# A change to a kernel

A Trainium2 kernel in Tile. Each change is traced through the code before it is run; then its result is given, and at the end why.

## The inputs

From the reference program:

~~~python
D_MODEL = 1024
BATCH = 1
SEQ = 512
DEPTH = 1
HG_HEADS = 4
HG_DK = 128
HG_DV = 128
HG_WIDTH = HG_HEADS * HG_DK
HG_CHUNK = 64
DA_HEADS = 4
DA_HEAD = 64
DA_VDIM = 2 * DA_HEAD
DA_QK_WIDTH = DA_HEADS * 2 * DA_HEAD
DA_WIDTH = DA_HEADS * DA_VDIM
Q_BLOCK = 128
ROPE_THETA = 10000.0
N_GROUPS = 4
EXPERTS_PER_GROUP = 8
N_EXPERTS = N_GROUPS * EXPERTS_PER_GROUP
TOP_K = 2
D_FF_EXPERT = 512
MOE_BLOCK = 128
EPS = 1e-6
IN_COLS = 4 * HG_WIDTH + 2 * DA_QK_WIDTH + DA_WIDTH + 2 * D_MODEL
N_MEM = 256
RMS_EPS = 1e-6
RW_HEADS = 8
RW_HEAD_DIM = 64
RW_WIDTH = RW_HEADS * RW_HEAD_DIM
RW_DECAY_LORA = 64
RW_AAA_LORA = 64
RW_GATE_LORA = 128
RW_GN_EPS = 64e-5
DSA_HEADS = 8
DSA_HEAD_DIM = 64
DSA_WIDTH = DSA_HEADS * DSA_HEAD_DIM
DSA_KV_RANK = 128
IDX_HEADS = 4
IDX_DIM = 64
IDX_TOPK_MAX = 256
X_HEADS = 4
X_HEAD_DIM = 256
X_WIDTH = X_HEADS * X_HEAD_DIM
N_EXPERTS_2 = N_GROUPS * EXPERTS_PER_GROUP
TOP_K_INNER = 2
D_EXPERT = 512
MOE_BLOCK_2 = 256
RW_COLS = sum(RW_SIZES)
def setup_inputs(seed=0):
    out = dict(first_inputs(seed))
    for name, value in second_inputs(seed + 1).items():
        if name != "x":
            out[name + "_2"] = value
    return out
def setup_inputs(seed=0):
    import zlib
    import numpy as np
    out = dict(_drawn_inputs(seed))
    spreads = {}
    factors = {'rw_w2_2': 5.525,
     'rw_a0_2': 3.102,
     'rw_k_k_2': 4.039,
     'rw_k_a_2': 3.235,
     'rw_ln_w_2': 3.67,
     'rw_ln_b_2': 5.35,
     'kv_norm_2': 5.374,
     'b_gate_2': 8.0,
     'norm_cross_2': 6.153,
     'norm_mem_2': 7.185,
     'b_router_g_2': 50.6,
     'b_router_e_2': 31.152,
     'norm_final_2': 7.755,
     'norm_ffn_2': 8.0}
    for name, (base, spread) in spreads.items():
        noise = np.random.default_rng([zlib.crc32(name.encode()), seed]).standard_normal(out[name].shape)
        drawn = base * np.exp(spread * noise) if base else spread * noise
        out[name] = jnp.asarray(drawn.astype(out[name].dtype))
    for name, factor in factors.items():
        out[name] = (out[name] * factor).astype(out[name].dtype)
    return out
~~~

## The kernel

This version passes the check below. Parts that the changes do not touch are left out, as marked.

~~~python
from contextlib import ExitStack
import itertools
import math
import numpy as np
import concourse.bass as bass
import concourse.tile as tile
from concourse import mybir
import concourse._compat as _compat
def _quiet(msg, *args, **kwargs):
    pass
_compat.warn_once_per_call_stack = _quiet
_compat.log.warn_once_per_call_stack = _quiet
try:
    bass.log.warn_once_per_call_stack = _quiet
except Exception:
    pass
F32 = mybir.dt.float32
F32R = mybir.dt.float32r
BF = mybir.dt.bfloat16
I32 = mybir.dt.int32
U32 = mybir.dt.uint32
AF = mybir.ActivationFunctionType
ALU = mybir.AluOpType
AX = mybir.AxisListType
PSUM = bass.MemoryType.PSUM
T = 512
# ... lines 27 to 34 stand in the diff
    return [_slots(w, k, n) for n in n_list for k in range(0, w.shape[0] // 128, 4)]
def _blocks256(w, n_list):
    n = w.shape[0] // 128
    a = [w[:, c:c + 256].reshape(n, 128, 256).transpose(1, 0, 2).reshape(128, n * 256)
         for m in n_list for c in (m, m + 256)]
    return a if n == 8 else [np.concatenate(a[i:i + 2], axis=1) for i in range(0, len(a), 2)]
def _cols(v):
    return v.reshape(-1, 128).T
def _router(g, wg, we, bg, be):
    w = np.concatenate([g[wg][0], g[we][0]], axis=1)
    w = np.ascontiguousarray(w.reshape(8, 128, 36).transpose(1, 0, 2).reshape(128, 288))
    return w, np.concatenate([g[bg][0], g[be][0]]).reshape(1, 36)
def _experts(w1, w3, w2):
    out = np.empty((32, 6, 128, 4, 512), np.float32)
    for j, w in enumerate((w1, w3)):
        out[:, 2 * j:2 * j + 2] = w.reshape(32, 2, 4, 128, 512).transpose(0, 1, 3, 2, 4)
    out[:, 4:6] = w2.reshape(32, 4, 128, 2, 512).transpose(0, 3, 2, 1, 4)
    return out.reshape(32, 6, 128, 2048)
def halves(w, a, b):
    return [w[j][:, h * 1024:(h + 1) * 1024] for j in range(a, b) for h in range(2)]
class Pack:
    def __init__(self):
        self.parts, self.at, self.n = [], {}, 0
    def add(self, name, a):
        self.at[name] = (self.n, a.shape[1])
        self.n += a.shape[1]
        self.parts.append(a)
    def array(self):
        return np.ascontiguousarray(np.concatenate(self.parts, axis=1), dtype=np.float32)
def prep(inp):
# ... lines 65 to 88 left out
    misc = np.concatenate([w[:, 1536:1792], w[:, 2432:2688]], axis=1)
    s = _blocks(misc, [0])
    ck = np.concatenate([w[:, 2688:2756], np.zeros((D, 60), np.float32), w[:, 2304:2432]], axis=1)
# ... lines 92 to 111 left out
    A["lora"] = np.concatenate([g["rw_w2_2"][0], g["rw_a2_2"][0]], axis=0)
    A["g2"] = np.ascontiguousarray(g["rw_g2_2"][0])
    wuk = g["w_uk_2"][0].transpose(1, 2, 0).reshape(4, 128, 128).transpose(1, 0, 2).reshape(128, 512)
    A["wukv"] = np.ascontiguousarray(np.concatenate([wuk, g["w_uv_2"][0].reshape(128, 512)], axis=1))
# ... lines 116 to 120 left out
    rope = np.concatenate([cs, cs, -sn, sn], axis=1)
# ... lines 122 to 129 left out
    cm.add("iota", np.tile(np.arange(256, dtype=np.float32)[None], (128, 1)))
    cm.add("tri", (i[:, None] < i[None, :]).astype(np.float32))
    cm.add("pidx", i[:, None].astype(np.float32))
    cm.add("m64", np.tile(64.0 * np.arange(1, 8, dtype=np.float32)[None], (128, 1)))
# ... lines 134 to 137 left out
    m = np.concatenate([i64[None, :] > i64[:, None], i64[None, :] >= i64[:, None]], axis=1).astype(np.float32)
# ... lines 139 to 142 left out
class Net:
    def __init__(self, tc, ins, out, at, dump=None):
        self.tc, self.nc, self.I, self.out, self.at = tc, tc.nc, ins, out, at
        self.dump = dump or {}
        self.es = ExitStack()
        self.pinned, self.late, self.moe_pool = False, None, None
        self.todo, self.ready, self.cur = [], [], []
        self.banks("a0", "a1", "a2", "a3")
    def d(self, name, ap):
        if name in self.dump:
            self.nc.gpsimd.dma_start(self.dump[name], ap)
    def split(self, hi, lo, src, scale=None, lo_eng=None):
        self.nc.scalar.activation(hi, src, AF.Copy)
        (lo_eng or self.nc.vector).tensor_sub(lo, src, hi.bitcast(F32))
    def mm3(self, out, l, r, start, stop):
        mm = self.mm
# ... lines 159 to 168 stand in the diff
        self.ps = es.enter_context(tc.tile_pool(name="ps", bufs=1, space=PSUM))
        P = self.P
        self.acc = P.tile([128, 4, D], F32, name="acc")
        n = sum(v[1] for v in self.at["consts"].values())
        self.cst = P.tile([128, n], F32, name="cst")
        self.dram = es.enter_context(tc.tile_pool(name="dram", bufs=1, space=bass.MemoryType.DRAM))
        self.eps = P.tile([128, 1], F32, name="eps")
        nc.vector.memset(self.eps, 1e-6)
    def c(self, name):
        o, n = self.at["consts"][name]
        return self.cst[:, o:o + n]
    def reset(self, t):
        self.nc.gpsimd.memset(t, 1.0)
        self.nc.gpsimd.memset(t[:, 0:512:64], 0.0)
        return t
    def col(self, t, table, name):
        o, n = self.at[table][name]
        return t[:, o:o + n]
    def bank(self, tag, shape=(128, 512), bufs=1, dt=F32):
        if tag == "a":
            self.nbank = (self.nbank + 1) % len(self.bset)
            tag, bufs = self.bset[self.nbank], 1
        return self.ps.tile(list(shape), dt, name="ps_" + tag, tag=tag, bufs=bufs)
    def banks(self, *tags):
        self.bset, self.nbank = tags, -1
# ... lines 194 to 196 left out
        nc.scalar.activation(out if junk is None else junk, x, AF.Square, accum_out=ss[:, 0:1])
# ... lines 198 to 221 left out
    def _norm_tp(self, xs, gain, hi, lo):
        nc = self.nc
        w = len(xs) * 128
        for k0 in (0, 4):
            banks = [self.bank("a") for _ in range(4)]
            for t, x in enumerate(xs):
                for k, b in enumerate(banks, k0):
                    nc.tensor.transpose(b[:, t * 128:(t + 1) * 128], x[:, k * 128:(k + 1) * 128], self.c("ident"))
            for k, b in enumerate(banks, k0):
# ... lines 231 to 249 left out
    def wslot(self, src, pool, tag="wslot"):
        n = src.shape[1] // 512
        t = pool.tile([128, n, 512], F32, name="wslot", tag=tag)
        self.nc.sync.dma_start(t, src.rearrange("p (k n) -> p k n", k=n))
        return t
    def plan(self, items, first, turn):
        assert not self.todo
        self.todo, self.where = list(items), itertools.chain(first, itertools.cycle(turn))
    def ahead(self, n):
        while self.todo and len(self.ready) < n:
            pool, tag = next(self.where)
            pool = {"late": self.late, "moe": self.moe_pool}.get(pool, pool)
            self.ready.append(self.wslot(self.todo.pop(0), pool, tag))
    def next(self):
        self.ahead(1)
        return self.ready.pop(0)
    def row(self):
# ... lines 267 to 269 left out
        return self.cur.pop(0)
    def dense(self, *a, **k):
        for _ in self.dense_steps(*a, **k):
            pass
    def dense_steps(self, nk, act, mode, evac, wk, split_bufs=4, nt=4, pre="d", pool=()):
        nc = self.nc
        banks = [self.bank(pre + str(j)) for j in range(4 if mode == "T" else nt)]
        for k in range(nk):
# ... lines 278 to 283 left out
            ah, al = [a[k] if isinstance(a, list) else a[:, k, :] for a in act]
            for j, b in enumerate(banks):
                c = slice(j * 128, (j + 1) * 128)
# ... lines 287 to 291 left out
        for j, b in enumerate(banks):
            evac(j, b)
    def dense256(self, nk, act, evac, wk, split_bufs, tags):
        banks = [self.bank(t) for t in tags]
        for k in range(nk):
# ... lines 297 to 302 left out
            for j, b in enumerate(banks):
                c = slice((k % 2) * 256 + j * 128, (k % 2) * 256 + j * 128 + 128)
                self.mm3(b, (wh[:, c], wl[:, c]), (act[0][:, k, :], act[1][:, k, :]), k == 0, k == nk - 1)
        for j, b in enumerate(banks):
            evac(j, b)
    def dense1(self, rings, late):
        tc, nc, I = self.tc, self.nc, self.I
        es = ExitStack()
        A = es.enter_context(tc.tile_pool(name="d1a", bufs=1))
        ex = ExitStack()
        B = ex.enter_context(tc.tile_pool(name="d1b", bufs=1, side="right"))
        wk = es.enter_context(tc.tile_pool(name="d1w", bufs=1))
        self.plan(halves(I["wd1"], 0, 27), [], [(es.enter_context(tc.tile_pool(name="ring1", bufs=2)), "wslot")])
# ... lines 316 to 318 left out
        big = lambda tag, shape=(128, 4, 512), dt=F32: B.tile(list(shape), dt, name=tag, tag=tag)
# ... lines 320 to 367 left out
        for i in range(2):
            nc.gpsimd.tensor_mul(cc[:, :, i, :], rope[:, :, 0:64], g4[:, 0, i][:, None, :].broadcast_to([128, 4, 64]))
            nc.gpsimd.tensor_mul(sx[:, :, i, :], rope[:, :, 64:128], g4[:, 1, i][:, None, :].broadcast_to([128, 4, 64]))
# ... lines 371 to 374 left out
        nc.vector.reduce_sum(lm[:, 0:2], lt, axis=AX.X)
# ... lines 376 to 399 left out
        for t in range(4):
            sq = k4([128, 1024])
            nc.gpsimd.tensor_mul(sq, raw[:, t, :], raw[:, t, :])
            nc.vector.reduce_sum(ss[:, t], sq.rearrange("p (i h d) -> p i h d", i=2, h=8), axis=AX.X)
# ... lines 404 to 406 left out
        for t in range(4):
            nv = raw[:, t, :].rearrange("p (i h d) -> p i h d", i=2, h=8)
            nc.vector.tensor_mul(nv, nv, rr[:, t][:, :, :, None].broadcast_to([128, 2, 8, 64]))
            a = k4([128, 2, 8, 64])
            bt = k4([128, 2, 8, 64])
            for i in range(2):
                nc.vector.tensor_mul(a[:, i], nv[:, i], cc[:, t, i][:, None, :].broadcast_to([128, 8, 64]))
                for s in range(2):
                    d0 = slice(s * 32, s * 32 + 32)
                    d1 = slice(32 - s * 32, 64 - s * 32)
                    nc.gpsimd.tensor_mul(bt[:, i, :, d0], nv[:, i, :, d1],
                                         sx[:, t, i, d0][:, None, :].broadcast_to([128, 8, 32]))
# ... lines 419 to 425 left out
        for h in range(4):
            vh = dv[:, :, h * 128:(h + 1) * 128]
            aT = B.tile([128, 4, 512], F32, name="aT", bufs=2)
            for i in range(4):
                n = (i + 1) * 128
                qs = slice(i * 128, n)
                st = wk.tile([128, 8], F32, name="da_st", bufs=4)
                ps = []
                for m in range(2):
                    r = slice(m * 64, (m + 1) * 64)
# ... lines 436 to 438 left out
                    nc.vector.reduce_max(st[:, m:m + 1], b[:, :n], axis=AX.X)
# ... lines 440 to 443 left out
                    ps.append(pe)
# ... lines 445 to 448 left out
                b = self.bank("a2")
# ... lines 450 to 452 left out
            b = self.bank("a2")
# ... lines 454 to 456 left out
        self.banks("a0", "a1", "a2")
# ... lines 458 to 479 left out
        self.banks("a3")
# ... lines 481 to 496 left out
        for h in range(4):
# ... lines 498 to 501 left out
            nc.vector.tensor_tensor(v4(dr), bh, bh[:, :, 31:32].broadcast_to([128, 8, 64]), op=ALU.subtract)
            nc.vector.tensor_tensor(v4(de), bh, bh[:, :, 63:64].broadcast_to([128, 8, 64]), op=ALU.subtract)
# ... lines 504 to 515 left out
        S = B.tile([128, 4, 128], F32, name="hgS", bufs=2)
        nc.vector.memset(S, 0.0)
        for m in range(4):
            tok = slice(m * 128, (m + 1) * 128)
            b = self.bank("a", (128, 4, 64))
            for h in range(4):
                for p in range(2):
                    c = slice(m * 128 + p * 64, m * 128 + p * 64 + 64)
                    nc.tensor.matmul(b[p * 64:(p + 1) * 64, h, :], krel[:, h, c], qrel[:, h, c], start=True, stop=True)
            sc = k2([128, 4, 64])
            nc.vector.tensor_mul(sc, b, self.c("inc64")[:, None, :].broadcast_to([128, 4, 64]))
# ... lines 527 to 531 left out
            for p in range(2):
                r = slice(p * 64, (p + 1) * 64)
                c = slice(m * 128 + p * 64, m * 128 + p * 64 + 64)
                So = S
                if 2 * m + p < 7:
# ... lines 537 to 539 left out
                    S = B.tile([128, 4, 128], F32, name="hgS", bufs=2)
# ... lines 541 to 596 left out
        ex.close()
# ... lines 598 to 607 left out
    def route_load(self, pool, wr_d, br_d, gain_d):
# ... lines 609 to 621 left out
        nc.vector.tensor_tensor(self.wr, self.wr, self.gain[:, :, None].broadcast_to([128, 8, 36]), op=ALU.mult)
    def warm(self, tag, n, x):
        b = self.bank(tag, (128, 64))
        for _ in range(n):
            self.nc.tensor.matmul(b, self.oneb, x[:, 0:64], start=True, stop=True)
    def route_half(self, i, tmp):
        nc = self.nc
        if i == 0:
            self.lps = self.bank("a3", (128, 4, 36))
            self.banks("a0", "a1", "a2")
        if i:
            xl = self.late.tile([128, 4, 512], F32, name="xl", tag="xg")
# ... lines 634 to 658 left out
    def moe(self, W, ring, memory=False):
        tc, nc = self.tc, self.nc
        es = ExitStack()
        L = es.enter_context(tc.tile_pool(name="moe", bufs=1))
        self.moe_pool = es.enter_context(tc.tile_pool(name="ringm", bufs=NM))
        acc, cm, br, rs, lps, gain = self.acc, self.cm, self.br, self.rs, self.lps, self.gain
        cget = lambda nm: self.col(cm, "constsm", nm)
        ident, iota, pidx = self.c("ident"), cget("iota"), cget("pidx")
# ... lines 667 to 671 left out
        xgs = lambda: self.late.tile([128, 8, 256], F32, name="xg", tag="xg")
# ... lines 673 to 699 left out
        nc.vector.tensor_tensor(ge, iota[:, None, 0:4].broadcast_to([128, 4, 4]),
                                mf[:, :, 0:1].broadcast_to([128, 4, 4]), op=ALU.is_equal)
        nc.vector.tensor_scalar(ge, ge, -1.0, 1.0e30, op0=ALU.add, op1=ALU.mult)
        em = L.tile([128, 4, 32], F32, name="em")
        nc.vector.tensor_tensor(em.rearrange("p t (g e) -> p t g e", g=4),
                                lg[:, :, 4:36].rearrange("p t (g e) -> p t g e", g=4),
                                ge[:, :, :, None].broadcast_to([128, 4, 4, 8]), op=ALU.add)
# ... lines 707 to 711 left out
        nc.vector.tensor_tensor(M, iota[:, None, None, 0:32].broadcast_to([128, 4, 2, 32]),
                                mf[:, :, 0:2][:, :, :, None].broadcast_to([128, 4, 2, 32]), op=ALU.is_equal)
        C = L.tile([128, 4, 32], BF, name="C")
        nc.vector.tensor_add(C, M[:, :, 0, :], M[:, :, 1, :])
        rps = self.bank("d2", (128, 5, 32))
# ... lines 717 to 724 left out
        nc.vector.tensor_tensor(mt, M, rps[:, 0:4, None, :].broadcast_to([128, 4, 2, 32]), op=ALU.mult)
        rk = L.tile([128, 3, 4, 2], F32, name="rk")
        nc.vector.reduce_sum(rk[:, 0], mt, axis=AX.X)
        m64 = cget("m64")
        q7 = L.tile([128, 8, 7], F32, name="q7")
        nc.vector.tensor_tensor(q7, rk[:, 0].rearrange("p t j -> p (t j)")[:, :, None].broadcast_to([128, 8, 7]),
                                m64[:, None, :].broadcast_to([128, 8, 7]), op=ALU.is_ge)
        nc.vector.reduce_sum(rk[:, 1].rearrange("p t j -> p (t j)"), q7, axis=AX.X)
        key = L.tile([128, 4, 2], F32, name="key")
        nc.vector.scalar_tensor_tensor(key, mf[:, :, 0:2], 64.0, rk[:, 0], op0=ALU.mult, op1=ALU.add)
        nc.vector.scalar_tensor_tensor(key, rk[:, 1], 1984.0, key, op0=ALU.mult, op1=ALU.add)
        cnt = L.tile([128, 32], F32, name="cnt")
        nc.vector.tensor_copy(cnt, rps[:, 4, :])
        G = L.tile([128, 4, 2], F32, name="G")
        gm = L.tile([128, 4, 32, 2], F32R, name="gm")
        def weights():
            g2 = L.tile([128, 4, 4], F32, name="ge2")
            nc.vector.tensor_tensor(g2, lg[:, :, 0:4], mv[:, 0, :, 0:1].broadcast_to([128, 4, 4]), op=ALU.subtract)
            nc.scalar.activation(g2, g2, AF.Exp)
            gw = L.tile([128, 8, 4], F32, name="gw")
            nc.vector.reduce_sum(gw[:, 0, :], g2, axis=AX.X)
            nc.vector.reciprocal(gw[:, 1, :], gw[:, 0, :])
            nc.vector.tensor_sub(gw[:, 2, :], mv[:, 1, :, 1], mv[:, 1, :, 0])
            nc.scalar.activation(gw[:, 3, :], gw[:, 2, :], AF.Exp)
            nc.vector.tensor_scalar(gw[:, 4, :], gw[:, 3, :], 1.0, None, op0=ALU.add)
            nc.vector.reciprocal(gw[:, 5, :], gw[:, 4, :])
            nc.vector.tensor_mul(G[:, :, 0], gw[:, 1, :], gw[:, 5, :])
            nc.vector.tensor_mul(G[:, :, 1], G[:, :, 0], gw[:, 3, :])
            nc.vector.tensor_tensor(mt, M, G[:, :, :, None].broadcast_to([128, 4, 2, 32]), op=ALU.mult)
            nc.vector.tensor_add(M[:, :, 0, :], mt[:, :, 0, :], mt[:, :, 1, :])
# ... lines 755 to 761 stand in the diff
                                         start=(t == 0 and i == 0), stop=(t == 3 and i == 1))
                if k % 2:
                    nc.scalar.activation(xg[:, k, :n], b[:, :n], AF.Copy, scale=gain[:, k:k + 1])
                else:
                    nc.vector.tensor_scalar(xg[:, k, :n], b[:, :n], gain[:, k:k + 1], None, op0=ALU.mult)
        def scat(sid):
            S = L.tile([128, 512], F32R, name="S")
# ... lines 769 to 775 stand in the diff
                b = self.bank("d%d" % j)
                for k in range(8):
                    if first and j == 0:
                        first(k)
                    for e, w in enumerate(halves):
                        r = slice(e * m, e * m + m)
                        nc.tensor.matmul(b[r, :], xg[:, k, c0 + e * m:c0 + e * m + m], w(2 * j + k // 4)[:, k % 4, :],
# ... lines 783 to 788 stand in the diff
            b = self.bank("d2", (128, 4, 128))
            for f in range(4):
# ... lines 791 to 800 stand in the diff
                        nc.tensor.matmul(b[r, :], hT[:, f, r], w(4 + n)[:, f, :], start=(f == 0), stop=(f == 3))
                c = slice(n * 512, (n + 1) * 512)
# ... lines 803 to 812 stand in the diff
        def extra():
            sid = L.tile([128, 1], F32, name="x_sid")
            nc.vector.memset(sid, -1.0)
            n = nc.values_load(exi[0:1, 16:17], min_val=0, max_val=15)
            with tc.For_i(0, n):
                e = nc.values_load(exi[0:1, 0:1], min_val=0, max_val=31)
                io = L.tile([128, 128], F32, name="x_io", tag="s1")
                nc.vector.memset(io, -1.0)
                nc.vector.tensor_scalar(io[:, 0:64], iota[:, 0:64], xt[:, 1, 0:1], None, op0=ALU.add)
# ... lines 822 to 828 stand in the diff
                                                   op0=ALU.is_equal, op1=ALU.add)
                    for j in range(2):
                        nc.vector.tensor_scalar(og[:, j, :], io, key[:, t, j:j + 1], G[:, t, j:j + 1],
                                                op0=ALU.is_equal, op1=ALU.mult)
                    nc.vector.tensor_add(og[:, 0, :], og[:, 0, :], og[:, 1, :])
                    nc.tensor.matmul(bg, og[:, 0, :], onec, start=(t == 0), stop=(t == 3))
                gc = L.tile([128, 1], F32, name="gc", bufs=4)
                nc.vector.tensor_copy(gc, bg[:, 0:1])
                xg = xgs()
                gather(oh, 128, xg)
                ws = {}
                def w(i):
                    if i not in ws:
                        ws[i] = self.wslot(W[e, i], ring)
                    return ws[i]
                ffn(xg, 0, [w], lambda: (gc, scat(sid)))
                nc.vector.tensor_copy(xt[:, 2, 0:15], xt[:, 1, 1:16])
                nc.vector.tensor_copy(xt[:, 1, 0:15], xt[:, 2, 0:15])
                nc.vector.tensor_copy(xt[:, 3, 0:15], xt[:, 0, 1:16])
                nc.vector.tensor_copy(xt[:, 0, 0:15], xt[:, 3, 0:15])
                nc.vector.tensor_copy(exi[:, 0:15], xt[:, 3, 0:15])
        def keys_values():
            m32 = xgs()
            nc.scalar.dma_start(m32, self.memd)
            mm = [yys().rearrange("p i (k n) -> p i k n", k=4) for _ in range(2)]
            mh, ml = [m[:, 0] for m in mm], [m[:, 1] for m in mm]
            for g in range(2):
                for q in range(2):
                    c = slice(2 * q, 2 * q + 2)
                    self.split(mh[g][:, c, :], ml[g][:, c, :], m32[:, 4 * g + 2 * q:4 * g + 2 * q + 2, :])
            self.kvd = self.dram.tile([2, 2, 128, 4, 256], F32, name="kvd")
            wo = L.tile([128, 4, 256], F32R, name="oh")
            for v in range(2):
                for i in range(2):
                    banks = [self.bank("a") for _ in range(2)]
                    for k in range(8):
                        raw = self.row()
                        if k % 2:
                            wh, wl = wo[:, 0:2, :].rearrange("p t n -> p (t n)"), wo[:, 2:4, :].rearrange("p t n -> p (t n)")
                        else:
                            wh = L.tile([128, 512], F32R, name="S")
                            wl = L.tile([128, 512], F32R, name="s1")
                        with tc.high_priority():
                            self.split(wh, wl, raw)
                        ah, al = mh[k // 4][:, k % 4, :], ml[k // 4][:, k % 4, :]
                        for j in range(2 if v else 4):
                            c = slice(j * 128, (j + 1) * 128)
                            if v:
                                out, l, r = banks[j], (ah[:, c], al[:, c]), (wh, wl)
                            else:
                                out, l, r = banks[j // 2][:, (j % 2) * 256:(j % 2) * 256 + 256], (wh[:, c], wl[:, c]), (ah, al)
                            first = k == 0 and (v == 1 or j % 2 == 0)
                            nc.tensor.matmul(out, l[0], r[0], start=first, stop=False, skip_group_check=True)
                            nc.tensor.matmul(out, l[0], r[1], start=False, stop=False, skip_group_check=True)
                            nc.tensor.matmul(out, l[1], r[0], start=False, stop=k == 7, skip_group_check=True)
                    o = m32[:, 4 * i:4 * i + 4, :]
                    for j in range(2):
                        nc.scalar.activation(o[:, 2 * j:2 * j + 2, :].rearrange("p k n -> p (k n)"), banks[j], AF.Copy)
# ... lines 887 to 952 stand in the diff
            ws = {}
            def half(e):
                def w(i):
                    while (i, e) not in ws:
                        n = len(ws)
# ... lines 958 to 964 stand in the diff
        return [W[2 * p + e, i] for p in range(16) for i in range(6) for e in range(2)]
    def dense2(self):
        tc, nc, I = self.tc, self.nc, self.I
        es = ExitStack()
        A = es.enter_context(tc.tile_pool(name="d2a", bufs=1))
        wk = es.enter_context(tc.tile_pool(name="d2w", bufs=1))
        self.plan(halves(I["wd2"], 0, 27), [], [(es.enter_context(tc.tile_pool(name="ring2", bufs=2)), "wslot")])
        k2 = lambda shape, dt=F32: wk.tile(shape, dt, name="k2", bufs=4)
        k3 = lambda shape, dt=F32: wk.tile(shape, dt, name="k3", bufs=3)
        big = lambda tag, shape=(128, 4, 512), dt=F32: A.tile(list(shape), dt, name=tag, tag=tag)
        dense = lambda nk, act, mode, evac, pre="d", pool=(): self.dense(nk, act, mode, evac, wk, split_bufs=3, pre=pre, pool=pool)
        ident = self.c("ident")
        n = sum(v[1] for v in self.at["cols2"].values())
        cols = A.tile([128, n], F32, name="cols2")
        nc.scalar.dma_start(cols, I["cols2"])
# ... lines 980 to 1017 left out
        xg = A.tile([128, 512], F32, name="xg")
        def ev_misc(j, b):
            if j < 2:
                shifted((xw, xg)[j], b, 12 + j)
# ... lines 1022 to 1040 left out
        nc.scalar.activation(xg, xg, AF.Tanh, scale=0.5)
# ... lines 1042 to 1045 left out
        for p in range(4):
            pc = slice(p * 128, (p + 1) * 128)
# ... lines 1048 to 1075 left out
        def gram(Gx, ms, s, x):
            w = (x.stop - x.start) * 64
            y = slice(x.start * 64, x.stop * 64)
            n = len(ms)
            bs = [self.bank("a", (128, n, 4, w)) for _ in range(2)]
            for i, m in enumerate(ms):
                for q in range(4):
                    for hp in range(2):
                        r = slice(hp * 64, hp * 64 + 64)
                        for u in range(2):
                            c = 2 * m + u
                            nc.tensor.matmul(bs[hp][u * 64:u * 64 + 64, i, q, :], BK[r, q, c, s, :],
                                             AR[r, q, c, x, :].rearrange("p s n -> p (s n)"), start=True, stop=True)
            for hp in range(2):
                gv = Gx[:, ms[0]:ms[0] + n].rearrange("p m (q e) n -> p m q e n", e=2)[:, :, :, hp, y]
                nc.vector.tensor_tensor(gv, bs[hp], mgram[:, None, None, y].broadcast_to([128, n, 4, w]), op=ALU.mult)
        for m in (0, 2):
            gram(GB, (m, m + 1), 0, slice(0, 1))
# ... lines 1094 to 1104 left out
        for u in range(31):
# ... lines 1106 to 1108 left out
            nc.vector.tensor_tensor(tv, Lsy[:, u, u + 1:32, None].broadcast_to(sh),
                                    Xs[:, 0, u, None, 0:u + 1].broadcast_to(sh), op=ALU.mult)
# ... lines 1111 to 1117 left out
        nc.vector.tensor_scalar(xg, xg, 0.5, 0.5, op0=ALU.mult, op1=ALU.add)
        for p in range(4):
            pc = slice(p * 128, (p + 1) * 128)
# ... lines 1121 to 1132 left out
        for m in range(4):
            gram(GK, (m,), 1, slice(0, 2))
        for m in (0, 2):
            gram(GB, (m, m + 1), 0, slice(1, 2))
        BKt = [big("r"), big("k")]
        for p in range(4):
            for s in range(2):
                sp = k2([128, 512])
                nc.vector.tensor_tensor(v4(sp), BK[:, p, :, s, :], Pc[:, p, :, None].broadcast_to([128, 8, 64]), op=ALU.mult)
# ... lines 1142 to 1155 left out
        b = self.bank("d2")
# ... lines 1157 to 1159 left out
        b = self.bank("d3", (128, 4, 4))
# ... lines 1161 to 1186 left out
        for i in range(1, 4):
            n = (i + 1) * 128
            sc = scs[i]
            for h in range(4):
                r = slice((h % 2) * 64, (h % 2) * 64 + 64)
# ... lines 1192 to 1200 left out
        def select():
            for i in range(1, 4):
# ... lines 1203 to 1206 left out
                for _ in range(16):
# ... lines 1208 to 1210 left out
                nc.vector.tensor_scalar(bias[:, bo[i]:bo[i] + n], sc[:, :n], -2.0e38, NEG, op0=ALU.is_gt, op1=ALU.mult)
# ... lines 1212 to 1224 left out
        for m in range(4):
            for u in range(2):
                lo, up = slice(u * 64, u * 64 + 32), slice(u * 64 + 32, u * 64 + 64)
# ... lines 1228 to 1245 left out
        def some(it, n):
            for _ in range(n):
                next(it, None)
        S = big("S", (128, 2, 4, 128))
        nc.gpsimd.memset(S, 0.0)
        self.pinned = True
        for c in range(8):
            m, u = divmod(c, 2)
            r = slice(u * 64, u * 64 + 64)
            So, Sn = S[:, c % 2], S[:, 1 - c % 2]
            b = self.bank("a", (128, 8, 64))
            for h in range(8):
                self.mm(b[r, h, :], GK[r, m, h, 0:64], Vt[r, m, h * 64:(h + 1) * 64], start=(h == 0), stop=False,
                                 skip_group_check=True)
            if c:
                for q in range(4):
                    self.mm(b[r, 2 * q:2 * q + 2, :].rearrange("p h n -> p (h n)"), AR[:, q, c, 0, :], So[:, q, :],
# ... lines 1263 to 1267 left out
            for h in range(8):
                self.mm(b[r, h, :], Z[r, m, h, :], R[r, h, :], start=True, stop=True)
# ... lines 1270 to 1272 left out
            bs = self.bank("a", (128, 4, 64))
            if c < 7:
                if c:
                    for e in range(2):
                        x = slice(e * 64, e * 64 + 64)
                        nc.gpsimd.tensor_tensor(Sn[x, :, x], So[x, :, x], Pc[x, :, c:c + 1].broadcast_to([64, 4, 64]),
                                                op=ALU.mult)
                for h in range(8):
                    o = bs[(h % 2) * 64:(h % 2) * 64 + 64, h // 2, :]
                    self.mm(o, BKt[1][r, m, h * 64:(h + 1) * 64], Vt[r, m, h * 64:(h + 1) * 64],
                                     start=(h < 2), stop=False, skip_group_check=True)
                for h in range(8):
                    o = bs[(h % 2) * 64:(h % 2) * 64 + 64, h // 2, :]
                    self.mm(o, BKt[0][r, m, h * 64:(h + 1) * 64], U[r, h, :], start=False, stop=False,
                                     skip_group_check=True)
                for e in range(2):
                    x = slice(e * 64, e * 64 + 64)
# ... lines 1290 to 1296 stand in the diff
                self.mm(o, Vt[r, m, h * 64:(h + 1) * 64], GK[r, m, h, 64:128], start=(h < 2), stop=False,
                                 skip_group_check=True)
                self.mm(o, U[r, h, :], GB[r, m, h, 64:128], start=False, stop=False, skip_group_check=True)
            if c:
                for q in range(4):
                    self.mm(yp[:, q, :], So[:, q, :], AR[:, q, c, 1, :], start=False, stop=False,
                                     skip_group_check=True)
            nc.scalar.activation(AR[:, :, c, 1, :], yp, AF.Copy)
            some(others, 1)
            some(select, 4)
        self.pinned = False
        for _ in select:
            pass
        g2w = big("Vt", (128, 512))
        nc.scalar.dma_start(g2w, I["g2"])
# ... lines 1312 to 1326 left out
        for p in range(4):
# ... lines 1328 to 1333 left out
            nc.tensor.matmul(b, g2w[:, p * 128:(p + 1) * 128], xg, start=True, stop=True)
# ... lines 1335 to 1337 left out
        for _ in others:
            pass
        def latent(h):
            r = slice((h % 2) * 64, (h % 2) * 64 + 64)
            b = self.bank(("d2", "a3")[h % 2])
# ... lines 1343 to 1349 left out
        for h in range(8):
            ql = qn
            pT = pTs[:, h % 2]
            bo_ = self.bank("d3")
            for i in range(4):
                n = (i + 1) * 128
                qs = slice(i * 128, n)
                b = self.bank(("d0", "d1", "a2")[turn % 3])
# ... lines 1358 to 1360 left out
                nc.vector.reduce_max(st[:, 0:1], b[:, :n], axis=AX.X)
# ... lines 1362 to 1366 left out
                b = self.bank(("d2", "a3")[turn % 2])
# ... lines 1368 to 1375 left out
            r = slice((h % 2) * 64, (h % 2) * 64 + 64)
            ol = k3([128, 512])
            nc.scalar.activation(ol, bo_, AF.Copy)
            b = self.bank("d2")
# ... lines 1380 to 1383 left out
        for i in range(2, 4):
            for x in range(2):
                self.dense256(8, hT, lambda j, b: ev_g(i, 2 * x + j, b), wk, 3, ("a0", "a1"))
        for i in range(2):
            for x in range(2):
# ... lines 1389 to 1391 left out
                self.dense256(4, ya, ev_a, wk, 3, ("a0", "a1"))
# ... lines 1393 to 1413 left out
    def cross(self, rings, late):
        tc, nc, I = self.tc, self.nc, self.I
# ... lines 1416 to 1418 left out
        ex = ExitStack()
        B = ex.enter_context(tc.tile_pool(name="xb", bufs=1, side="right"))
# ... lines 1421 to 1440 left out
        for i in range(2):
            self.dense(8, hT, "T", lambda j, b: nc.scalar.activation(qx[:, 4 * i + j, :], b, AF.Copy), A, split_bufs=3)
            oT.append(A.tile([128, 2, 4, 512], F32R, name="oT%d" % i, tag="hT0" if i else "oT"))
            for h in range(2 * i, 2 * i + 2):
                pT = B.tile([128, 2, 512], F32, name="xpT", bufs=2)
                for g in range(2):
                    b = self.bank("a0", (128, 2, 256))
# ... lines 1448 to 1452 left out
                    nc.vector.reduce_max(st[:, 0, :], b, axis=AX.X)
# ... lines 1454 to 1459 left out
                    nc.vector.tensor_tensor(pe, pe, st[:, 3, :, None].broadcast_to([128, 2, 256]), op=ALU.mult)
                    b = self.bank("a1", (128, 2, 256))
# ... lines 1462 to 1472 left out
        ex.close()
# ... lines 1474 to 1483 left out
        tc, nc, I = self.tc, self.nc, self.I
# ... lines 1485 to 1499 left out
def net(tc, I, out, at, dump=None):
    N = Net(tc, I, out, at, dump)
    N.persistent()
    def rings(es, n, table, name, first, mid=[]):
        pre = es.enter_context(tc.tile_pool(name="route", bufs=1, side="right"))
# ... lines 1505 to 1509 left out
        k = len(first)
        z, yy, xg, m = ("late", "wslot"), ("late", "yy"), ("late", "xg"), ("moe", "wslot")
        seq = [x] * 2 + [y] * NRING
        if k == 3:
            seq += [yy] * 2 + [z] * 2 + [x] * 2 + [y] + [xg] + [m] * NM
            turn = [y] * (NRING - 1) + [z] * 2 + [x] * 2 + [y] + [m] * NM
        else:
            seq += [z] * 2 + [x] * 2 + [y] + [yy] * 2 + [y] * 5 + [xg] + [m] * NM
            turn = [y] + [z] * 2 + [x] * 2 + [y] * (NRING - 1) + [m] * NM
        N.plan(first + w[:12 * KVP] + mid + w[12 * KVP:], seq, turn)
        r.append(x[0])
    def late(es):
        N.late = es.enter_context(tc.tile_pool(name="late", bufs=2, side="right"))
    es, r = ExitStack(), []
    N.dense1(lambda first: rings(es, 1, "cols1", "norm_moe", first, [I["wd2"][j] for j in range(27, 35)]),
             lambda: late(es))
    N.d("x1", N.acc)
    N.moe(I["wm1"], r.pop(), True)
    es.close()
    N.banks("a0", "a1", "a2", "a3")
# ... lines 1530 to 1533 left out
    N.cross(lambda first: rings(es, 2, "cols2", "norm_ffn_2", first), lambda: late(es))
    N.d("h2", N.acc)
    N.moe(I["wm2"], r.pop())
# ... lines 1537 to 1542 left out
def kernel(**inputs):
# ... lines 1544 to 1546 left out
    at = A.pop("_at")
    nc = _bacc.Bacc("TRN2", target_bir_lowering=False, num_devices=1)
    I = {}
# ... lines 1550 to 1553 left out
        I[name] = nc.dram_tensor("in_%s_dram" % name, a.shape, mybir.dt.from_np(a.dtype), kind="ExternalInput").ap()
# ... lines 1555 to 1559 left out
~~~

## The check

Each version is built for the chip and then run in the instruction-level simulator with its race detector on. The run must end, and the outputs must be finite and agree with the reference within bounds. A version can fail by a data race, a semaphore race, a deadlock, NaN or inf, wrong values, a read of memory that it has not written, or a refusal by the build. The simulator fills memory that was never written with NaN and refuses most reads of bytes that still belong to an earlier tile. Tile gives a tile its slot at its first write; tiles of one tag take their slots in the order in which the code first writes them, while other ready work may be reordered; a deadlock over slots is found when the kernel is built.

## Change 1, to the kernel above

~~~diff
--- before.py
+++ after.py
@@ -27,8 +27,8 @@
 D = 1024
 NEG = -1.0e30
 NRING = 7
-KVP = 9
-NM = 1
+KVP = 8
+NM = 2
 def _slots(w, k0, n0):
     return w[k0 * 128:(k0 + 4) * 128, n0:n0 + 512].reshape(4, 128, 512).transpose(1, 0, 2).reshape(128, 2048)
 def _blocks(w, n_list):
@@ -159,10 +159,11 @@
         mm(out, l[0], r[0], start=start, stop=False)
         mm(out, l[0], r[1], start=False, stop=False)
         mm(out, l[1], r[0], start=False, stop=stop)
-    def mm(self, *a, **k):
-        i = self.nc.tensor.matmul(*a, **k)
+    def pin(self, i):
         if self.pinned:
             self.tc.keep_in_program_order(i)
+    def mm(self, *a, **k):
+        self.pin(self.nc.tensor.matmul(*a, **k))
     def persistent(self):
         tc, nc, es = self.tc, self.nc, self.es
         self.P = es.enter_context(tc.tile_pool(name="persist", bufs=1))
@@ -755,7 +756,7 @@
             self.split(gm[:, :, :, 0], gm[:, :, :, 1], M[:, :, 0, :])
         def gather(oh, n, xg, ks=range(8)):
             for k in ks:
-                b = self.bank("a", bufs=4)
+                b = self.bank(("d3", "a3")[k % 2])
                 for t in range(4):
                     for i in range(2):
                         nc.tensor.matmul(b[:, :n], xs[i][:, t, k * 128:(k + 1) * 128], oh[:, t, :n],
@@ -769,7 +770,7 @@
             nc.vector.tensor_scalar(S, krow[:, 0, :], sid, None, op0=ALU.is_equal)
             nc.vector.scalar_tensor_tensor(S, krow[:, 1, :], sid, S.bitcast(F32), op0=ALU.is_equal, op1=ALU.add)
             return S
-        def ffn(xg, c0, halves, rest, first=None):
+        def ffn(xg, c0, halves, rest, first=None, fill=lambda n: None):
             m = 128 // len(halves)
             hb = []
             for j in range(2):
@@ -783,6 +784,7 @@
                                          start=(k == 0), stop=(k == 7))
                 hb.append(b)
             gcol, S = rest()
+            fill(2)
             s1 = L.tile([128, 512], F32, name="s1")
             nc.scalar.activation(s1, hb[0], AF.Silu)
             nc.vector.tensor_mul(s1, hb[1], s1)
@@ -791,10 +793,11 @@
                 nc.tensor.transpose(b[:, f, :], s1[:, f * 128:(f + 1) * 128], ident)
             hT = L.tile([128, 4, 128], F32, name="hidT")
             nc.scalar.activation(hT, b, AF.Copy)
+            fill(1)
             yy = yys()
             y = [yy[:, i, :] for i in range(2)]
             for n in range(2):
-                b = self.bank("a", bufs=4)
+                b = self.bank("a")
                 for f in range(4):
                     for e, w in enumerate(halves):
                         r = slice(e * m, e * m + m)
@@ -803,10 +806,11 @@
                 nc.scalar.activation(y[0][:, c], b, AF.Copy, scale=gcol)
                 nc.vector.scalar_tensor_tensor(y[1][:, c], b, gcol, y[0][:, c].bitcast(F32),
                                                op0=ALU.mult, op1=ALU.subtract)
+            fill(1)
             for n in range(2):
                 c = slice(n * 512, (n + 1) * 512)
                 for t in range(4):
-                    b = self.bank("a", bufs=4)
+                    b = self.bank("a")
                     for i in range(2):
                         nc.tensor.matmul(b, S[:, t * 128:(t + 1) * 128], y[i][:, c], start=(i == 0), stop=(i == 1))
                     nc.vector.tensor_add(acc[:, t, c], acc[:, t, c], b)
@@ -822,7 +826,7 @@
                 nc.vector.tensor_add(sid[0:64], pidx[0:64], xt[0:64, 1, 0:1])
                 oh = L.tile([128, 4, 256], F32R, name="oh")
                 og = L.tile([128, 2, 128], F32, name="x_og", tag="hidT")
-                bg = self.bank("d3", (128, 2))
+                bg = self.bank("d2", (128, 2))
                 for t in range(4):
                     nc.vector.tensor_scalar(oh[:, t, 0:128], io, key[:, t, 0:1], None, op0=ALU.is_equal)
                     nc.vector.scalar_tensor_tensor(oh[:, t, 0:128], io, key[:, t, 1:2], oh[:, t, 0:128].bitcast(F32),
@@ -887,66 +891,66 @@
                     nc.scalar.dma_start(self.kvd[v, i], o)
         krow = L.tile([128, 2, 512], F32, name="krow", tag="krow")
         gcs = []
+        def blocks():
+            ex = L.tile([128, 4, 32], F32, name="ex")
+            e7 = L.tile([128, 32, 16], F32, name="e7", tag="oh")
+            nc.vector.tensor_tensor(e7[:, :, 0:7], cnt[:, :, None].broadcast_to([128, 32, 7]),
+                                    m64[:, None, :].broadcast_to([128, 32, 7]), op=ALU.is_gt)
+            nc.vector.reduce_sum(ex[:, 0, :], e7[:, :, 0:7], axis=AX.X)
+            nc.vector.memset(ex[:, 1, :], 1.0)
+            nc.vector.tensor_tensor_scan(ex[:, 2, :], ex[:, 1, :], ex[:, 0, :], 0.0, op0=ALU.mult, op1=ALU.add)
+            xt = L.tile([128, 4, 16], F32, name="xt")
+            i16 = iota[:, 0:16]
+            e8 = e7.rearrange("p e i -> p (e i)").rearrange("p (i e) -> p i e", e=32)
+            nc.vector.tensor_tensor(e8, i16[:, :, None].broadcast_to([128, 16, 32]),
+                                    ex[:, 2, None, :].broadcast_to([128, 16, 32]), op=ALU.is_ge)
+            nc.vector.reduce_sum(xt[:, 0, :], e8, axis=AX.X)
+            nc.vector.tensor_tensor(e8, e8, ex[:, 0, None, :].broadcast_to([128, 16, 32]), op=ALU.mult)
+            nc.vector.reduce_sum(xt[:, 1, :], e8, axis=AX.X)
+            nc.vector.tensor_sub(xt[:, 1, :], i16, xt[:, 1, :])
+            nc.vector.tensor_scalar(xt[:, 1, :], xt[:, 1, :], 2048.0, 2048.0, op0=ALU.mult, op1=ALU.add)
+            nc.vector.scalar_tensor_tensor(xt[:, 1, :], xt[:, 0, :], 64.0, xt[:, 1, :], op0=ALU.mult, op1=ALU.add)
+            nc.vector.tensor_scalar(xt[:, 0, :], xt[:, 0, :], 31.0, None, op0=ALU.min)
+            exi = L.tile([128, 17], I32, name="exi")
+            nc.vector.tensor_copy(exi[:, 0:16], xt[:, 0, :])
+            nc.vector.tensor_copy(exi[:, 16:17], ex[:, 2, 31:32])
+            return xt, exi
+        def onehot(p):
+            kq = L.tile([128, 4, 2], F32, name="kq", bufs=2)
+            nc.vector.tensor_scalar(kq, key, -128.0 * p, None, op0=ALU.add)
+            oh = L.tile([128, 4, 256], F32R, name="oh")
+            for t in range(4):
+                nc.vector.tensor_scalar(oh[:, t, :], iota[:, 0:256], kq[:, t, 0:1], None, op0=ALU.is_equal)
+                nc.vector.scalar_tensor_tensor(oh[:, t, :], iota[:, 0:256], kq[:, t, 1:2], oh[:, t, :].bitcast(F32),
+                                               op0=ALU.is_equal, op1=ALU.add)
+            return oh
+        def gates(oh, p):
+            for q in range(2):
+                b = self.bank("d2", (128, 2, 2))
+                for t in range(4):
+                    e = 2 * (p + q)
+                    nc.tensor.matmul(b.rearrange("p e i -> p (e i)"), oh[:, t, q * 128:q * 128 + 128],
+                                     gm[:, t, e:e + 2, :].rearrange("p e i -> p (e i)"), start=(t == 0), stop=(t == 3))
+                gc = L.tile([128, 1], F32, name="gc", bufs=4)
+                for e in range(2):
+                    r = slice(e * 64, e * 64 + 64)
+                    nc.vector.reduce_sum(gc[r], b[r, e, :], axis=AX.X)
+                gcs.append(gc)
+        self.banks("a0", "a1", "a2")
+        oh, xg, xg2 = onehot(0), xgs(), None
         for p in range(16):
-            if p == 0:
-                self.banks("a0", "a1", "a2", "a3")
-            if p == KVP and memory:
-                keys_values()
-            if p == 2:
-                ex = L.tile([128, 4, 32], F32, name="ex")
-                e7 = L.tile([128, 32, 16], F32, name="e7", tag="oh")
-                nc.vector.tensor_tensor(e7[:, :, 0:7], cnt[:, :, None].broadcast_to([128, 32, 7]),
-                                        m64[:, None, :].broadcast_to([128, 32, 7]), op=ALU.is_gt)
-                nc.vector.reduce_sum(ex[:, 0, :], e7[:, :, 0:7], axis=AX.X)
-                nc.vector.memset(ex[:, 1, :], 1.0)
-                nc.vector.tensor_tensor_scan(ex[:, 2, :], ex[:, 1, :], ex[:, 0, :], 0.0, op0=ALU.mult, op1=ALU.add)
-                xt = L.tile([128, 4, 16], F32, name="xt")
-                i16 = iota[:, 0:16]
-                e8 = e7.rearrange("p e i -> p (e i)").rearrange("p (i e) -> p i e", e=32)
-                nc.vector.tensor_tensor(e8, i16[:, :, None].broadcast_to([128, 16, 32]),
-                                        ex[:, 2, None, :].broadcast_to([128, 16, 32]), op=ALU.is_ge)
-                nc.vector.reduce_sum(xt[:, 0, :], e8, axis=AX.X)
-                nc.vector.tensor_tensor(e8, e8, ex[:, 0, None, :].broadcast_to([128, 16, 32]), op=ALU.mult)
-                nc.vector.reduce_sum(xt[:, 1, :], e8, axis=AX.X)
-                nc.vector.tensor_sub(xt[:, 1, :], i16, xt[:, 1, :])
-                nc.vector.tensor_scalar(xt[:, 1, :], xt[:, 1, :], 2048.0, 2048.0, op0=ALU.mult, op1=ALU.add)
-                nc.vector.scalar_tensor_tensor(xt[:, 1, :], xt[:, 0, :], 64.0, xt[:, 1, :], op0=ALU.mult, op1=ALU.add)
-                nc.vector.tensor_scalar(xt[:, 0, :], xt[:, 0, :], 31.0, None, op0=ALU.min)
-                exi = L.tile([128, 17], I32, name="exi")
-                nc.vector.tensor_copy(exi[:, 0:16], xt[:, 0, :])
-                nc.vector.tensor_copy(exi[:, 16:17], ex[:, 2, 31:32])
-            if p % 2 == 0:
-                kq = L.tile([128, 4, 2], F32, name="kq", bufs=2)
-                nc.vector.tensor_scalar(kq, key, -128.0 * p, None, op0=ALU.add)
-                oh = L.tile([128, 4, 256], F32R, name="oh")
-                for t in range(4):
-                    nc.vector.tensor_scalar(oh[:, t, :], iota[:, 0:256], kq[:, t, 0:1], None, op0=ALU.is_equal)
-                    nc.vector.scalar_tensor_tensor(oh[:, t, :], iota[:, 0:256], kq[:, t, 1:2], oh[:, t, :].bitcast(F32),
-                                                   op0=ALU.is_equal, op1=ALU.add)
-                xg = xgs()
-                if p:
-                    gather(oh, 256, xg)
-            c0 = (p % 2) * 128
             def rest():
+                nonlocal oh
                 if p == 0:
                     weights()
                     for j in range(2):
-                        b = self.bank("a", bufs=4)
+                        b = self.bank("a")
                         for t in range(4):
                             nc.tensor.transpose(b[:, t * 128:(t + 1) * 128], key[:, t, j:j + 1].to_broadcast([128, 128]), ident)
                         nc.scalar.activation(krow[:, j, :], b, AF.Copy)
-                if p % 2 == 0:
-                    for q in range(2):
-                        b = self.bank("d3", (128, 2, 2))
-                        for t in range(4):
-                            e = 2 * (p + q)
-                            nc.tensor.matmul(b.rearrange("p e i -> p (e i)"), oh[:, t, q * 128:q * 128 + 128],
-                                             gm[:, t, e:e + 2, :].rearrange("p e i -> p (e i)"), start=(t == 0), stop=(t == 3))
-                        gc = L.tile([128, 1], F32, name="gc", bufs=4)
-                        for e in range(2):
-                            r = slice(e * 64, e * 64 + 64)
-                            nc.vector.reduce_sum(gc[r], b[r, e, :], axis=AX.X)
-                        gcs.append(gc)
+                    gates(oh, 0)
+                    oh = onehot(2)
+                    gates(oh, 2)
                 sid = L.tile([128, 1], F32, name="sid", bufs=2)
                 nc.vector.tensor_scalar(sid, pidx, 128.0 * p, None, op0=ALU.add)
                 return gcs.pop(0), scat(sid)
@@ -958,7 +962,22 @@
                         ws[n // 2, n % 2] = self.next()
                     return ws[i, e]
                 return w
-            ffn(xg, c0, [half(0), half(1)], rest, None if p else lambda k: gather(oh, 256, xg, (k,)))
+            def fill(n):
+                nonlocal xg2
+                if 0 < p < 14:
+                    xg2 = xg2 or xgs()
+                    for _ in range(2 * n if p == 1 else n):
+                        gather(oh, 256, xg2, (units.pop(0),))
+            if p % 2 == 0:
+                xg, xg2, units = xg2 or xg, None, list(range(8))
+            ffn(xg, (p % 2) * 128, [half(0), half(1)], rest, None if p else lambda k: gather(oh, 256, xg, (k,)), fill)
+            if p == 1:
+                xt, exi = blocks()
+            if p == KVP - 1 and memory:
+                keys_values()
+            if p % 2 and p < 13:
+                oh = onehot(p + 3)
+                gates(oh, p + 3)
         extra()
         es.close()
     def pairs(self, W):
@@ -1290,7 +1309,7 @@
                     if c:
                         nc.vector.tensor_add(Sn[x, :, x], Sn[x, :, x], bs[x])
                     else:
-                        nc.vector.tensor_copy(Sn[x, :, x], bs[x])
+                        nc.scalar.activation(Sn[x, :, x], bs[x], AF.Copy)
             yp = self.bank("a", (128, 4, 64))
             for h in range(8):
                 o = yp[(h % 2) * 64:(h % 2) * 64 + 64, h // 2, :]
~~~

### Trace

1. Hunks in order.
- `KVP` 9 to 8, `NM` 1 to 2: pool `ringm` gains a slot; the plan's split point and slot sequence change.
- `pin` split out of `mm`.
- `gather`: bank tag `d3` or `a3` by `k % 2`.
- `ffn`: new `fill` calls 2, 1, 1; `bufs=4` dropped from `bank("a")`.
- `extra`: `bg` moves from `d3` to `d2`.
- `blocks`, `onehot`, `gates` become functions; `gates` uses `d2`; rotation is `a0..a2`; tags `oh`, `kq`, `gc`, `xg`.
- Loop tail: gather spread over `fill`, `blocks()` after p=1, `keys_values()` after p=7, `onehot(p + 3)` after odd p.
- `dense2`: PSUM-to-SBUF copy of `bs[x]` moves to ScalarE.

2. `pin` and `bufs`. `mm` emits the same matmul and the same pin. `bank` overwrites `bufs` with 1 for tag "a", so dropping `bufs=4` alters nothing. PSUM tags remain a0..a3 and d0..d3, eight banks.

3. `units` accounting. At even p, `units = list(range(8))`. A `ffn` calls `fill` with 2+1+1 = 4.
- p=0: `0 < p` is false, nothing popped.
- p=1: doubled, 4+2+2 = 8 pops, k=0..7 into `xg2`.
- p=2: 4 pops (k=0..3); p=3: 4 pops (k=4..7).
- p=12, 13: the last eight, for pairs 14 and 15.
- p=14, 15: no fill.
No pop hits an empty list, and every `xg2` has all eight k rows written over `:256` before the swap `xg = xg2 or xg`. Does `xg2 or xg` work on a tile? It needs the truth value of a tile object; the Trainium skill does not say, and no printed line shows a refusal.

4. Which `oh` does each gather see?
- p=0: `first` is called only for j=0, k=0..7, before `rest()`, so the lambda sees `onehot(0)`. `rest` then runs `gates(oh, 0)`, `oh = onehot(2)`, `gates(oh, 2)`.
- p=1: `fill` gathers with `onehot(2)`, used at p=2, 3. Afterwards `oh = onehot(4)`.
- p=2, 3 gather `onehot(4)`, used at p=4, 5. After p=3 comes `onehot(6)`.
- After p=11 comes `onehot(14)`, gathered at p=12, 13, used at p=14, 15. `p < 13` stops further ones.
The key offset `-128.0 * p` matches the consuming pair in each case.

5. Tag `oh` has one slot (pool `moe`, bufs=1). Can a newer tile of the tag displace one that is still to be read?
- `e7` in `blocks()` is written after p=1's `ffn`, where `onehot(2)` has its last read; `onehot(4)` follows `e7`'s last read.
- `wo` in `keys_values` (name "oh") is written after p=7's `ffn`. `onehot(8)` was made after p=5 and gathered at p=6, 7, so it is finished. `onehot(10)` is made after `keys_values()` returns.
- In `extra`, `oh` follows `onehot(14)`, last read at p=13.
Each tile's last read stands in program order before the next first write, so no slot cycle arises.

6. Tag `gc`, bufs=4, and the `gcs` order. p=0 appends g0..g3 and pops g0; g0 is read in p=0, g1 in p=1. After p=1, `gates(oh, 4)` writes g4, g5 into the slots of g0, g1, both read out; g2..g5 are live, four. After p=3, g6, g7 replace g2, g3. After p=11, g14, g15. Sixteen appended, sixteen popped in pair order. Both halves of `gc` are written by `reduce_sum(gc[r], b[r, e, :])`. `gm` is written in `weights()`, called before the first `gates`. Tag `kq` is read only inside `onehot`.

7. Tag `xg` in pool `late`, bufs=2. During p=1 the live tiles are xg(0,1) and `xg2`: two. At p=2 the new `xg2` takes the slot of xg(0,1), whose last read is p=1's first matmuls. Does `m32 = xgs()` make a third? After p=7, xg(6,7) is read out and xg(8,9) is live, so `m32` takes the free slot. Its last reads are the stores to `self.kvd`, inside `keys_values`. At p=8 the next `xg2` takes it back. This is why the call must follow an odd p, and `KVP - 1` = 7 is odd. In `extra`, `xgs()` finds both slots free of later readers.

8. The plan also parks one weight tile under `("late", "xg")`. When is it read out?
- k=3: the xg entry sits at index 2+7+2+2+2+1 = 16, item 13 of `w` after the three `first` items, if `w` is whole slots as `pairs` lists them. That is pair 1, n=1, so `ws[0, 1]`, read in the j=0 matmuls at k=0..3 of p=1, before `fill(2)` creates `xg2`. Until then it shares the two slots with xg(0,1).
- Other branch: index 2+7+2+2+1+2+5 = 21; the length of `first` is in lines left out. Any item of pair 1 with n below 8 is read before `fill(2)`.
`NM` entries come after the xg entry, so its index is unchanged. The definition of `w` and `x` in `rings` is left out.

9. Weight order. `w[:12 * KVP]` is 96 items, pairs 0..7; `mid` has eight items, consumed by `self.row()` in `keys_values` after p=7; `w[96:]` starts pair 8. Consumer and plan agree. `turn` grows to 6+2+2+1+2 = 13 entries, with two consecutive `m` matching `bufs=NM`. A pair holds twelve tiles, each read once in fetch order (n = 2i+e, i rising), so a slot recurring after 13 items was read out a pair earlier.

10. PSUM banks. `hb` holds d0, d1 across `rest()` and `fill(2)`; `gather` uses d3 and a3 only, each evacuated into `xg[:, k, :n]` right after its group `start=(t == 0 and i == 0)`. `gates` on d2 finishes its `reduce_sum` reads before the transpose tile on d2. `lps` holds a3 until the routing code reads it; its reads precede `key`, which `onehot(0)` needs, and the first a3 gather is k=1 of p=0. In `extra`, `bg` on d2 is copied to `gc` before `gather` and `ffn`. `keys_values` takes two banks per round from three: (x, x+1), then (x+2, x), and x is evacuated before reuse. After `moe`, `N.banks` restores four.

11. Moved reads. `xt`, `exi` are now locals of `moe` assigned at p=1, read by `extra` later. `cnt` is copied from `rps` before the loop, which also frees d2.

12. ScalarE copy. `bs[x]` is PSUM fp32, `Sn[x, :, x]` SBUF fp32 on the same partitions 0..63 or 64..127, both of shape [64, 4, 64]. The Trainium skill, "PSUM — Partial Sum Buffer", lets ScalarE read PSUM and warns of two engines on one bank and quadrant; at c=0 the only other user of `bs` is TensorE, whose writes the copy depends on. The off-diagonal blocks of `Sn` keep the `memset` zeros. Its ScalarE neighbour, the copy of `yp`, uses another bank.

13. SBUF space. `ringm` grows by one slot of 4×512×4 = 8192 bytes per partition; the change removes no tile. The pool totals depend on lines left out, so the sum cannot be formed.

14. Weighing. No printed line yields a race, a stale read, a slot cycle or a wrong index. The open risks are the extra 8 KiB and the parked `xg` weight tile in the second branch, both hinging on omitted lines. The riskiest new access is `m32` sharing tag `xg` with a prefetched `xg2`, closed by `if p == KVP - 1 and memory` falling after odd p=7. The version is expected to pass.

Verdict before the run: it passes the check (chance of passing: 66 in 100).

### Result

The version passed the check.

## Why change 1 passed

A near version deadlocked:

~~~text
DeadlockException: Deadlock detected!
Tile wslot_4558 (needed by I-4559, InstDMACopy from kernel.py::253) is waiting for a slot of tag 'wslot' (without tag= or offset=, a tile's tag is its name) of pool 'ringm' (bufs=2); all of that tag's slots are held by wslot_4341, wslot_4344.
Tile wslot_4332 (needed by I-4333, InstDMACopy from kernel.py::253) is waiting for a slot of tag 'xg' of pool 'late' (bufs=2); all of that tag's slots are held by xg_4007, xg_4008.
[cut]
~~~

From that version to this one:

~~~diff
--- before.py
+++ after.py
@@ -160,8 +160,9 @@
         mm(out, l[0], r[1], start=False, stop=False)
         mm(out, l[1], r[0], start=False, stop=stop)
-    def mm(self, *a, **k):
-        i = self.nc.tensor.matmul(*a, **k)
+    def pin(self, i):
         if self.pinned:
             self.tc.keep_in_program_order(i)
+    def mm(self, *a, **k):
+        self.pin(self.nc.tensor.matmul(*a, **k))
     def persistent(self):
         tc, nc, es = self.tc, self.nc, self.es
@@ -963,10 +964,11 @@
                 return w
             def fill(n):
-                for _ in range(n if p < 14 else 0):
-                    gather(oh, 256, xg2, (units.pop(0),))
+                nonlocal xg2
+                if 0 < p < 14:
+                    xg2 = xg2 or xgs()
+                    for _ in range(2 * n if p == 1 else n):
+                        gather(oh, 256, xg2, (units.pop(0),))
             if p % 2 == 0:
-                if p:
-                    xg = xg2
-                xg2, units = None if p == 14 else xgs(), list(range(8))
+                xg, xg2, units = xg2 or xg, None, list(range(8))
             ffn(xg, (p % 2) * 128, [half(0), half(1)], rest, None if p else lambda k: gather(oh, 256, xg, (k,)), fill)
             if p == 1:
@@ -1308,5 +1310,5 @@
                         nc.vector.tensor_add(Sn[x, :, x], Sn[x, :, x], bs[x])
                     else:
-                        nc.vector.tensor_copy(Sn[x, :, x], bs[x])
+                        nc.scalar.activation(Sn[x, :, x], bs[x], AF.Copy)
             yp = self.bank("a", (128, 4, 64))
             for h in range(8):
~~~

The weak spot is tag `xg` of pool `late`, `bufs=2`, which holds both the gathered activations from `xgs()` and the one weight tile that the plan parks under `("late", "xg")`. The deciding rule comes from the check's statement and the message: a tile takes its slot at its first write and waits while all slots of its tag are held.

In the near version `fill` ran for every `p < 14`, so `fill(2)` at p=0 already wrote `xg2`. Two gathered tiles, `xg_4007` and `xg_4008` in the message, then held both slots when the parked weight `wslot_4332` needed one. The first tile is read through p=1, the second only from p=2. A parked weight that pair 1 needs cannot load until the first tile is freed, and that waits on pair 1's matmuls. The `ringm` wait of `wslot_4558` is likely downstream; the message is cut.

Here `if 0 < p < 14` with `xg2 = xg2 or xgs()` delays the second tile to `fill(2)` of p=1, after the `hb` matmuls that read items n=0..7 of that pair. `2 * n if p == 1` makes up the lost trip: 4+2+2 = 8 gathers. The exact pair and n of the parked item depend on unprinted lines of `rings`.

On a chip. No chip run of this version is shown, and a pass in the simulator leaves that open.

The trace in hindsight. The forecast was right. Step 8 decided it: it found the parked `xg` weight and tied its release to reads preceding `fill(2)` at p=1, the very cycle the near version hit. Steps 3 and 7 supported it. Step 8 rested on left-out lines: its item 13 assumes `w` is the list from `pairs`, and the second branch (index 21) was left conditional on the length of `first`. Step 13 could not form the sum. The result settles three doubts for the build and simulator: the extra 8192 bytes fit, `xg2 or xg` works on a tile, and the second branch's parked tile causes no slot cycle.

To carry over. When a change prefetches a tile earlier under a tag with few slots, list every tile that uses that tag, including weight tiles a plan parks there, and check that the new first write, and each later first write under the tag, comes after the last read of the one it must replace.
